# A change to a kernel

A Trainium2 kernel in raw Bass. Each change is traced through the code before it is run; then its result is given, and at the end why.

## The inputs

From the reference program:

~~~python
D_MODEL = 2048
BATCH = 1
SEQ = 256
DEPTH = 2
HEAD_DIM = 128
GRID_W = 64
BLOCK = 128
EPS = 1e-6
A_HEADS = 8
NA_ROWS = 8
NA_COLS = 16
B_Q_HEADS = 8
B_KV_HEADS = 2
AXIAL_THETA = 10000.0
C_Q_HEADS = 12
C_KV_HEADS = 4
C_WINDOW = 128
C_SIDE_BLOCKS = -(-C_WINDOW // BLOCK)
D_DILATIONS = ((128, 1), (512, 4), (2048, 16))
D_GROUPS = len(D_DILATIONS)
D_SLOTS = 4
D_Q_HEADS = D_GROUPS * D_SLOTS
ROPE_THETA = 500000.0
ROPE_DIMS = HEAD_DIM // 4
FFN_HIDDEN = ((-(-8 * D_MODEL // 3)) + 255) // 256 * 256
N_EVEN = (DEPTH + 1) // 2
N_ODD = DEPTH // 2
AB_IN = (3 * A_HEADS + B_Q_HEADS + 2 * B_KV_HEADS) * HEAD_DIM
AB_OUT = (A_HEADS + B_Q_HEADS) * HEAD_DIM
CD_IN = (C_Q_HEADS + 2 * C_KV_HEADS + D_Q_HEADS + 2 * D_SLOTS) * HEAD_DIM
CD_OUT = (C_Q_HEADS + D_SLOTS) * HEAD_DIM
kernel_name = "hybrid_natten_axial_window_dilated_encoder"
_drawn_inputs = setup_inputs
def setup_inputs(seed: int = 0) -> dict:
    key = jax.random.key(seed)
    ks = jax.random.split(key, 20)
    nrm = lambda k, shape, sc: jax.random.normal(k, shape, jnp.float32) * sc
    gain = lambda k, shape: 1.0 + 0.05 * jax.random.normal(k, shape, jnp.float32)
    return {
        "x": nrm(ks[0], (BATCH, SEQ, D_MODEL), 1.0),
        "attn_norm": gain(ks[1], (DEPTH, D_MODEL)),
        "ffn_norm": gain(ks[2], (DEPTH, D_MODEL)),
        "ab_w_in": nrm(ks[3], (N_EVEN, D_MODEL, AB_IN), D_MODEL ** -0.5),
        "ab_w_out": nrm(ks[4], (N_EVEN, AB_OUT, D_MODEL), AB_OUT ** -0.5),
        "a_q_norm": gain(ks[5], (N_EVEN, HEAD_DIM)),
        "a_k_norm": gain(ks[6], (N_EVEN, HEAD_DIM)),
        "a_rpb": nrm(ks[7], (N_EVEN, A_HEADS, 2 * NA_ROWS - 1, 2 * NA_COLS - 1), 0.5),
        "b_q_norm": gain(ks[8], (N_EVEN, HEAD_DIM)),
        "b_k_norm": gain(ks[9], (N_EVEN, HEAD_DIM)),
        "cd_w_in": nrm(ks[10], (N_ODD, D_MODEL, CD_IN), D_MODEL ** -0.5),
        "cd_w_out": nrm(ks[11], (N_ODD, CD_OUT, D_MODEL), CD_OUT ** -0.5),
        "c_q_norm": gain(ks[12], (N_ODD, HEAD_DIM)),
        "c_k_norm": gain(ks[13], (N_ODD, HEAD_DIM)),
        "c_sink": nrm(ks[14], (N_ODD, C_Q_HEADS), 0.5),
        "d_q_norm": gain(ks[15], (N_ODD, HEAD_DIM)),
        "d_k_norm": gain(ks[16], (N_ODD, HEAD_DIM)),
        "w_gate": nrm(ks[17], (DEPTH, D_MODEL, FFN_HIDDEN), D_MODEL ** -0.5),
        "w_up": nrm(ks[18], (DEPTH, D_MODEL, FFN_HIDDEN), D_MODEL ** -0.5),
        "w_down": nrm(ks[19], (DEPTH, FFN_HIDDEN, D_MODEL), FFN_HIDDEN ** -0.5),
    }
def setup_inputs(seed=0):
    import zlib
    import numpy as np
    out = dict(_drawn_inputs(seed))
    spreads = {}
    factors = {'attn_norm': 2.739,
     'a_q_norm': 5.45,
     'a_k_norm': 6.192,
     'b_q_norm': 8.0,
     'b_k_norm': 8.0,
     'c_q_norm': 8.0,
     'c_k_norm': 8.0,
     'c_sink': 8.0,
     'd_q_norm': 8.0,
     'd_k_norm': 8.0}
    for name, (base, spread) in spreads.items():
        noise = np.random.default_rng([zlib.crc32(name.encode()), seed]).standard_normal(out[name].shape)
        drawn = base * np.exp(spread * noise) if base else spread * noise
        out[name] = __import__('jax').numpy.asarray(drawn.astype(out[name].dtype))
    for name, factor in factors.items():
        out[name] = (out[name] * factor).astype(out[name].dtype)
    return out
~~~

## The kernel

This version passes the check below. Parts that the changes do not touch are left out, as marked.

~~~python
from contextlib import ExitStack
import concourse.bass as bass
from concourse import mybir
F32 = mybir.dt.float32
F32R = mybir.dt.float32r
BF16 = mybir.dt.bfloat16
ALU = mybir.AluOpType
ACT = mybir.ActivationFunctionType
AX = mybir.AxisListType
P = 128
SEQ = 256
TOK = SEQ // P
D_MODEL = 2048
FFN = 5632
DH = 128
N = 512
KC = D_MODEL // P
HC = FFN // P
XT = D_MODEL // N
HT = FFN // N
EPS = 1e-6
SCALE = DH ** -0.5
RING = 4
LEAD = RING - 1
UC = 2
KU = KC // UC
DOWN_UNITS = [(k, 2) for k in range(0, 20, 2)] + [(k, 1) for k in range(20, 24)] + [(k, 2) for k in range(24, HC, 2)]
DU = len(DOWN_UNITS)
assert DU % RING == 0 and KU % RING == 0 and sum(n for _, n in DOWN_UNITS) == HC
AB_TILES = [(8, "kv_b", 0), (6, "q_b", 0), (7, "q_b", 4), (0, "q_a", 0), (2, "k_a", 0), (4, "v_a", 0),
            (1, "q_a", 4), (3, "k_a", 4), (5, "v_a", 4)]
CD_TILES = [(8, "k_d", 0), (5, "q_d", 0), (6, "q_d", 4), (7, "q_d", 8), (3, "k_c", 0), (4, "v_c", 0),
            (0, "q_c", 0), (1, "q_c", 4), (2, "q_c", 8), (9, "v_d", 0)]
AB_ITEMS = ([("b", h, 25 + 2 * h, 30 + 2 * h, 32 + 2 * h) for h in range(8)]
            + [("a", h, t, t + 4, t + 6) for h, t in enumerate((48, 50, 52, 54, 72, 73, 74, 75))])
CD_ITEMS = ([("d", s, 41 + 4 * s, 46 + 4 * s, 82 + s) for s in range(4)]
            + [("c", h, t, t + 4, t + (6 if h < 4 else 5)) for h, t in enumerate(
                (65, 67, 69, 71, 73, 74, 75, 76, 81, 82, 83, 84))])
AB_CHUNKS = list(range(8, 16)) + list(range(8))
CD_CHUNKS = list(range(8)) + list(range(12, 16)) + list(range(8, 12))
CHUNK_OF = {"a": 0, "b": 8, "c": 0, "d": 12}
MASK_OF = {"c": 0, "d": 1}
OUT_UNITS = [(n, k) for half in range(2) for n in range(2) for k in range(4 * half, 4 * half + 4)]
OUT_UNITS += [(n, k) for n in range(2, XT) for k in range(KU)]
OUT_END = [max(i for i, (tile, _) in enumerate(OUT_UNITS) if tile == n) for n in range(XT)]
PAIR_UNITS = 2 * KU
# ... lines 47 to 62 left out
        self.finished = finished_before
        self.finish_rank = {}
# ... lines 65 to 82 left out
    def exp_tick(self, n):
        kind, _, at, *_ = self.items[n]
        return at + (3 if kind == "d" else 2)
    def qk_tick(self, p, after):
        return KU * (p + 1) + after
    def tile_of(self, kind, head):
        for p, (_, k, h0) in enumerate(self.tiles):
            if k == kind and h0 <= head < h0 + 4:
                return p
        raise KeyError((kind, head))
def plan():
    ph, u, a, b, f, th = {}, 0, 0, 0, 0, 2 * XT
    mixers = []
    heads = qk = finished = 0
    last_users = {}
    for layer, (tiles, items, chunks) in enumerate(((AB_TILES, AB_ITEMS, AB_CHUNKS), (CD_TILES, CD_ITEMS, CD_CHUNKS))):
# ... lines 99 to 102 left out
        heads, qk, finished = heads + len(items), qk + len(m.qk_tiles), finished + len(m.finish_rank)
# ... lines 104 to 114 left out
    def __init__(self, eng, sem):
        self.eng, self.sem, self.n = eng, sem, 0
    def then(self, ins):
        self.n += 1
        ins.then_inc(self.sem, 1)
        self.eng.wait_ge(self.sem, self.n)
def encoder(nc, x, attn_gain, ffn_gain, ab_w_in, ab_w_out, a_gain, a_bias, b_gain, cd_w_in, cd_w_out,
            cd_gain, cd_gain_rot, sink, w_gate, w_up, w_down, ident, ident16, masks, axial, partial, out):
    ph, mixers, n_units = plan()
    with ExitStack() as ctx:
        def sb(name, shape, dt=F32, c=ctx):
            return c.enter_context(nc.sbuf_tensor(name, shape, dt))
        def sem(name):
            return ctx.enter_context(nc.semaphore(name))
        psum = ctx.enter_context(nc.psum_tensor("psum", [P, 8, N], F32))
        ACC = [psum[:, 0:2, :], psum[:, 2:4, :]]
        SCORES = 2
        TBANK = 5
        OBANK = 7
        sb("front_pad", [P, 480])
        x_res = sb("x_res", [P, TOK, D_MODEL])
        xt_hi = sb("xt_hi", [P, KC, SEQ], F32R)
# ... lines 137 to 142 left out
        turn_sb = sb("turn_sb", [P, 4, SEQ])
        land_sb = sb("land_sb", [P, 4, TOK, 4, 32])
# ... lines 145 to 211 left out
        t_read = [sem("t0_read"), sem("t1_read")]
        turned = sem("turned")
        tile_split = sem("tile_split")
        x_stored = sem("x_stored")
# ... lines 216 to 225 left out
        gain_ready = sem("gain_ready")
        qk_ready = sem("qk_ready")
        l_full = sem("l_full")
        biased = sem("biased")
# ... lines 230 to 238 left out
        def t_bank(f):
            return psum[:, TBANK + f % 2, :].rearrange("p (c t) -> p c t", c=2)
        def wait_read(eng, *fills):
            for f in fills:
                eng.wait_ge(t_read[f % 2], f // 2 + 1)
        def o_bank():
            return psum[:, OBANK, 0:SEQ]
        def heads_of(s, n):
            return s[:, :, 0:n * DH].rearrange("p t (h d) -> p t h d", d=DH)
        def keys_tensor(kind):
            return {"kv_b": kt_b, "k_a": kt_a, "k_c": kt_c, "k_d": kt_d}[kind]
        def query_tile(kind, h0):
            return {"q_b": qt_b, "q_a": qt_a, "q_c": qt_c, "q_d": qt_d}[kind][:, h0 // 4]
        def query(kind, h, tok):
            return {"a": qt_a, "b": qt_b, "c": qt_c, "d": qt_d}[kind][:, h // 4, tok, h % 4, :]
        def keys(kind, h):
            kt = {"a": kt_a, "b": kt_b, "c": kt_c, "d": kt_d}[kind]
            return kt[:, h // 4, :, :, h % 4, :].rearrange("p a t i -> p t a i")
        def pt_of(layer, n):
            if layer == 0:
                return ab_pt[:, n % 2]
            return d_pt[:, n] if n < 4 else cd_pt[:, n % 2]
        def residual_use(layer, name, n):
            p = ph[name, layer]
            if name == "down":
                return 0, n + p["a"]
            return (1, p["b"]) if n == 1 else (0, p["a"] + max(n - 1, 0))
        def residual_units(layer, name, n):
            p = ph[name, layer]
            return p["u"] + (OUT_END[n] + 1 if name == "out" else (n + 1) * DU)
        def wait_residual(eng, layer, name, n):
            pair, use = residual_use(layer, name, n)
            eng.wait_ge(acc_free[pair], use * 2 + 2)
        def turn_count(layer, name, n):
            return n + (ph[name, layer]["th"] - 2 * XT) // 2 + 1
        def split_count(layer, name, half):
            return ph[name, layer]["th"] - 2 * XT + half + 1
        RES = {("out", 0): 0, ("down", 0): XT, ("out", 1): 2 * XT, ("down", 1): 3 * XT}
        LN_OF = {("out", 0): 1, ("down", 0): 2, ("out", 1): 3}
        GAIN_OF = [0, 2, 1, 3]
        w_in = [ab_w_in, cd_w_in]
        w_out = [ab_w_out, cd_w_out]
        CONST, CONST2 = 16, 16 * 8
        block_dram = nc.dram_tensor("block_dram", (P, 4, TOK * 4 * 32), F32, kind="Internal").ap()
        block = ctx.enter_context(nc.Block())
        @block.sync
        def _(sp):
            def load(u, slot, src, c0, n, cols, first=False):
                if not first:
                    sp.wait_ge(lo_ready, u - RING + 1)
                rows = src[c0 * P:(c0 + n) * P, cols].rearrange("(c p) n -> p c n", p=P)
                sp.dma_start(w_raw[:, slot, 0:n, :], rows).then_inc(w_loaded[slot], 16)
            def load_input(j):
                xv = x.rearrange("(t p) n -> p t n", p=P)
                sp.dma_start(x_res[:, :, j * N:(j + 1) * N], xv[:, :, j * N:(j + 1) * N]).then_inc(x_loaded[j], 16)
            def move_qk(layer, v):
                m = mixers[layer]
                for q, p in enumerate(m.qk_tiles):
                    _, kind, h0 = m.tiles[p]
                    run = TOK * 32 * (2 if kind == "kv_b" else 4)
                    at = m.qk_tick(p, 2) + RING + LEAD + 1
                    if v == at:
                        sp.wait_ge(qk_blocks, m.qk0 + q + 1)
                        sp.dma_start(block_dram[:, :, 0:run], turn_sb[:, :, 0:run]).then_inc(blocks_out, 16)
                    if v == at + 1:
                        sp.wait_ge(blocks_out, 16 * (m.qk0 + q + 1))
                        if kind[0] == "q" and m.finish_rank[p]:
                            sp.wait_ge(qk_ready, m.finish_rank[p])
                        dst = land_sb[:] if kind[0] == "q" else keys_tensor(kind)[:, h0 // 4]
                        dst = dst.rearrange("p a t c i -> p a (t c i)")
                        for b in range(4):
                            src = block_dram[:, b, 0:run].rearrange("(a j) x -> j a x", a=4)
                            sp.dma_start(dst[32 * b:32 * b + 32], src).then_inc(qk_landed, 16)
            constants = [(axial_sb[:], axial, const2_loaded), (b_gain_sb[:], b_gain, const2_loaded),
                         (gain_a[:], a_gain, const2_loaded), (sink_sb[:], sink, const2_loaded),
# ... lines 314 to 318 left out
            for layer in range(2):
                m = mixers[layer]
                for p, (col, _, _) in enumerate(m.tiles):
                    for k in range(KU):
# ... lines 323 to 326 left out
                        load(u, k % RING, w_in[layer], UC * k, UC, slice(col * N, col * N + N), first=u < RING)
                        if RING <= u < RING + len(constants) // 2:
                            for dst, src, loaded in constants[2 * (u - RING):2 * (u - RING) + 2]:
                                sp.dma_start(dst, src).then_inc(loaded, 16)
                for i, (n, k) in enumerate(OUT_UNITS):
                    move_qk(layer, KU * len(m.tiles) + i)
                    load(ph["out", layer]["u"] + i, i % RING, w_out[layer], m.chunks[UC * k], UC,
                         slice(n * N, n * N + N))
# ... lines 335 to 343 left out
        def _(pe):
            def unit(u, slot, hi, lo, chunks, pair, use, first, last):
                pe.wait_ge(lo_ready, u + 1)
                for tok in range(TOK):
# ... lines 348 to 350 left out
                    for c, chunk in enumerate(chunks):
                        acc = ACC[pair][:, tok, :]
                        nc.tensor.matmul(acc, hi[:, chunk, ts], w_hi[:, slot, c, :], start=first and c == 0, stop=False)
                        nc.tensor.matmul(acc, hi[:, chunk, ts], w_lo[:, slot, c, :], start=False, stop=False)
                        end = last and c == len(chunks) - 1
                        mm = nc.tensor.matmul(acc, lo[:, chunk, ts], w_hi[:, slot, c, :], start=False, stop=end)
                    if last and tok == 0:
                        mm.then_inc(acc_done[pair], 1)
                mm.then_inc(unit_used, 1)
            def use_positive(use, tok):
                return not isinstance(use, int) or use > 0
            def wait_t_free(f):
                if f >= 2:
                    wait_read(pe, f - 2)
            def transposes(src, bank):
                for c in range(2):
                    for tok in range(TOK):
                        mm = nc.tensor.transpose(t_bank(bank)[:, c, tok * P:tok * P + P], src(c, tok), ident_sb[:])
                mm.then_inc(t_full, 1)
            def attention(layer, t):
                m = mixers[layer]
                for n, (kind, h, _, at, _) in enumerate(m.items):
                    if t == at:
                        f = m.fill["p", n]
                        pe.wait_ge(probs_ready, m.head0 + n + 1)
                        pe.wait_ge(t_read[0], XT + f)
                        slot = 0 if kind == "d" else n % 3
                        transposes(lambda kt, qt: probs[:, slot, qt, kt * P:kt * P + P], 0)
                for n in m.pv:
                    kind, h, _, _, at = m.items[n]
                    if t == at:
                        r = m.pv_rank[n]
                        pe.wait_ge(t_read[0], XT + m.fill["p", n] + 1)
                        vt = {"a": v_a, "b": v_b, "c": v_c, "d": v_d}[kind]
                        vh = {"a": h, "b": h // 4, "c": h // 3, "d": h}[kind]
                        vp = {"a": m.tile_of("v_a", h) if kind == "a" else 0, "b": 0,
                              "c": m.v_tiles[0], "d": m.v_tiles[-1]}[kind]
                        pe.wait_ge(acc_free[0], TOK * (ph["in", layer]["a"] + vp + 1))
                        if m.head0 + r:
                            pe.wait_ge(ot_ready, m.head0 + r)
                        for kt in range(TOK):
                            mm = nc.tensor.matmul(o_bank(), vt[:, kt, vh * DH:vh * DH + DH],
                                                  pt_of(layer, n)[:, kt, :], start=kt == 0, stop=kt == TOK - 1)
                        mm.then_inc(o_full, 1)
                for n, (kind, h, at, *_) in enumerate(m.items):
                    if t == at:
                        need = {"a": ("k_a", h), "b": ("q_b", h), "c": ("q_c", h), "d": ("q_d", 8 + h)}[kind]
                        p = m.tile_of(*need)
                        pe.wait_ge(qk_ready, m.finish_rank[p] + 1)
                        if kind in "cd" and n in (0, 4):
                            pe.wait_ge(const2_loaded, CONST2)
                        for what, count in m.bank_waits[n].items():
                            pe.wait_ge({"biased": biased, "exp_done": exp_done}[what], count)
                        for g, b in enumerate(m.banks[n]):
                            qh = 4 * g + h
                            kh = {"a": h, "b": h // 4, "c": h // 3, "d": h}[kind]
                            for tok in range(TOK):
                                dst = psum[:, SCORES + b, tok * SEQ:tok * SEQ + SEQ]
                                if kind in "cd":
                                    nc.tensor.matmul(dst, ident16_sb[:], mask_sb[:, MASK_OF[kind] + g, tok, :],
                                                     start=True, stop=False)
                                mm = nc.tensor.matmul(dst, query(kind, qh, tok), keys(kind, kh),
                                                      start=kind in "ab", stop=True)
                        mm.then_inc(l_full, 1)
            def input_transposes(j):
                pe.wait_ge(x_loaded[j], 16)
                for half in range(2):
                    wait_t_free(2 * j + half)
                    transposes(lambda c, tok: x_res[:, tok, (4 * j + 2 * half + c) * P:(4 * j + 2 * half + c + 1) * P],
                               half)
            pe.wait_ge(ident_loaded, 16)
            input_transposes(0)
            for layer in range(2):
                m, pi, po, pu, pd = mixers[layer], *(ph[s, layer] for s in ("in", "out", "up", "down"))
                for p in range(len(m.tiles)):
                    for k in range(KU):
                        t = KU * p + k
                        if layer == 0 and p == 0 and k % 2 == 0 and k // 2 + 1 < XT:
                            input_transposes(k // 2 + 1)
                        if p == 0:
                            if layer == 0:
                                wait_read(pe, k)
                            else:
                                pe.wait_ge(tile_split, split_count(0, "down", k))
                        unit(pi["u"] + t, k % RING, xt_hi, xt_lo, (2 * k, 2 * k + 1), 0, pi["a"] + p, k == 0, k == KU - 1)
                        attention(layer, t)
                for i, (n, k) in enumerate(OUT_UNITS):
# ... lines 438 to 443 left out
                    if i < PAIR_UNITS:
                        attention(layer, KU * len(m.tiles) + i)
                def up_tile(i, first):
                    for half in range(2):
                        for k in range(KU):
                            if first and half == 0:
                                pe.wait_ge(tile_split, split_count(layer, "out", k))
                            unit(i * (2 * KU) + (pu["u"] + half * KU + k), k % RING, xt_hi, xt_lo, (2 * k, 2 * k + 1),
                                 half, i + (pu["a"] if half == 0 else pu["b"]), k == 0, k == KU - 1)
                up_tile(0, True)
                with pe.Fori(0, HT - 1) as j:
                    up_tile(j + 1, False)
                def down_tile(n, first):
                    for k, (c0, nch) in enumerate(DOWN_UNITS):
                        if first:
                            pe.wait_ge(tile_split, split_count(layer, "up", (c0 + nch - 1) // 2))
                        unit(n * DU + (pd["u"] + k), k % RING, ht_hi, ht_lo, range(c0, c0 + nch), 0, n + pd["a"],
                             k == 0, k == DU - 1)
# ... lines 462 to 465 left out
        def _(act):
            def split(u, slot, n=UC, ring_full=True):
                act.wait_ge(w_loaded[slot], loads(u, slot))
                if ring_full:
                    act.wait_ge(unit_used, u - RING + 1)
                nc.scalar.activation(w_hi[:, slot, 0:n, :], w_raw[:, slot, 0:n, :], ACT.Copy).then_inc(hi_ready, 1)
            def loads(u, slot):
                if isinstance(u, int):
                    return 16 * (u // RING + 1)
                return u * (16 // RING) + 16 - (16 // RING) * slot
            def tok_done(pair, tok, uses, units):
                if tok == 0:
                    act.wait_ge(acc_done[pair], uses)
                else:
                    act.wait_ge(unit_used, units)
            def fill_to_xt(f_count, bank, chunk, gain, gain_col):
                act.wait_ge(t_full, f_count)
                for c in range(2):
                    ins = nc.scalar.activation(chunk_of(xt_hi, chunk, c), t_bank(bank)[:, c, :], ACT.Copy,
                                               scale=gain_of(gain, gain_col, c))
                ins.then_inc(t_hi, 1)
            def chunk_of(t, chunk, c):
                return t[:, bass.ds(chunk + c, 1), :].rearrange("p c t -> p (c t)")
            def gain_of(gain, col, c):
                return gain_x[:, gain, bass.ds(col + c, 1)]
            def residual_ssq(layer, name, n):
                wait_residual(act, layer, name, n)
                act.wait_ge(ssq_done, n + XT * LN_OF[name, layer])
                for tok in range(TOK):
                    ins = nc.scalar.activation(stage[2][:, tok, :], stage[0][:, tok, :], ACT.Square,
                                               accum_out=ssq[:, tok, bass.ds(n, 1)])
                ins.then_inc(ssq_done, 1)
            def residual_hi(layer, name, n):
                gain = GAIN_OF[LN_OF[name, layer]]
                act.wait_ge(turned, turn_count(layer, name, n))
                for half in range(2):
                    for c in range(2):
                        ins = nc.scalar.activation(chunk_of(xt_hi, n * 4 + 2 * half, c), turn_sb[:, 2 * half + c, :],
                                                   ACT.Copy, scale=gain_of(gain, n * 4 + 2 * half, c))
                    ins.then_inc(t_hi, 1)
            def store(n):
                dst = out.rearrange("(t p) n -> p t n", p=P)
                for tok in range(TOK):
                    act.wait_ge(acc_free[0], n * 2 + (2 * ph["down", 1]["a"] + tok + 1))
                    act.dma_start(dst[:, tok, bass.ds(n * N, N)], stage[0][:, tok, :]).then_inc(stored, 16)
            def silu(layer, i):
                pu = ph["up", layer]
                for tok in range(TOK):
                    tok_done(0, tok, i + (pu["a"] + 1), i * (2 * KU) + (pu["u"] + KU))
                    ins = nc.scalar.activation(stage[0][:, tok, :], ACC[0][:, tok, :], ACT.Silu,
                                               scale=rstd[:, 2 * layer + 1, tok:tok + 1])
                    ins.then_inc(acc_free[0], 1)
            def hidden_hi(layer, i):
                act.wait_ge(turned, turn_count(layer, "up", i))
                for half in range(2):
                    nc.scalar.activation(ht_hi[:, bass.ds(i * 4 + 2 * half, 2), :], turn_sb[:, 2 * half:2 * half + 2, :],
                                         ACT.Copy).then_inc(t_hi, 1)
            def evacuate(layer, p):
                m, pi = mixers[layer], ph["in", layer]
                _, kind, h0 = m.tiles[p]
                if p == 0:
                    act.wait_ge(rstd_ready, 2 * layer + 1)
# ... lines 528 to 530 left out
                for tok in range(TOK):
# ... lines 532 to 534 left out
                    if kind == "kv_b":
                        nc.scalar.activation(v_b[:, tok, :], acc[:, 2 * DH:], ACT.Copy, scale=scale)
                        nc.scalar.activation(stage[0][:, tok, 0:2 * DH], acc[:, 0:2 * DH], ACT.Copy,
                                             scale=scale).then_inc(acc_free[0], 1)
                    elif kind[0] == "v":
                        dst = {"v_a": v_a, "v_c": v_c, "v_d": v_d}[kind][:, tok, h0 * DH:h0 * DH + N]
                        nc.scalar.activation(dst, acc, ACT.Copy, scale=scale).then_inc(acc_free[0], 1)
                    else:
                        nc.scalar.activation(stage[0][:, tok, :], acc, ACT.Copy, scale=scale).then_inc(acc_free[0], 1)
            def attention(layer, t):
                m = mixers[layer]
                for n in m.pv:
                    kind, h, _, _, at = m.items[n]
                    if t == at + 1:
                        r = m.pv_rank[n]
                        act.wait_ge(o_full, m.head0 + r + 1)
                        nc.scalar.activation(ht_hi[:, CHUNK_OF[kind] + h, :], o_bank(),
                                             ACT.Copy).then_inc(ot_hi_ready, 1)
                for q, p in enumerate(m.qk_tiles):
                    _, kind, h0 = m.tiles[p]
                    cols = 2 * DH if kind == "kv_b" else N
                    if t == m.qk_tick(p, 0):
                        act.wait_ge(acc_free[0], 2 * (ph["in", layer]["a"] + p + 1))
                        nc.scalar.activation(stage[1][:, :, 0:cols], stage[0][:, :, 0:cols],
                                             ACT.Square).then_inc(sq_ready, 1)
                    if t == m.qk_tick(p, 8 if kind[-1] != "a" else 7) and p in m.finish_rank:
                        act.wait_ge(qk_landed, 64 * (m.qk0 + q + 1))
                        if kind != "k_a":
                            dst = query_tile(kind, h0).rearrange("p t c (a i) -> p (t c) a i", a=4)
                            src = land_sb[:].rearrange("p a t c i -> p (t c) a i")
                            nc.scalar.activation(dst, src, ACT.Copy).then_inc(qk_ready, 1)
                            continue
                        tile = kt_a[:, h0 // 4].rearrange("p a t c i -> p (a t c i)")
                        if h0 == 0:
                            act.wait_ge(const2_loaded, CONST2)
                            nc.scalar.activation(gain_qk[:], gain_a[:, 0:1], ACT.Copy,
                                                 scale=gain_a[:, 1:2]).then_inc(gain_ready, 1)
                            act.wait_ge(gain_ready, 1)
                        nc.scalar.activation(tile, tile, ACT.Copy, scale=gain_qk[:]).then_inc(qk_ready, 1)
                for n, (kind, h, _, at, _) in enumerate(m.items):
                    if t == at + 1:
                        f = m.fill["p", n]
                        act.wait_ge(t_full, 2 * XT + f + 1)
                        if kind != "d" and n >= (2 if layer == 0 else 6):
                            act.wait_ge(o_full, m.head0 + m.pv_rank[n - 2] + 1)
                        nc.scalar.activation(pt_of(layer, n), t_bank(0), ACT.Copy).then_inc(t_read[0], 1)
                for n, (kind, h, at, *_) in enumerate(m.items):
                    if t == m.exp_tick(n):
                        act.wait_ge(negmax_ready, m.head0 + n + 1)
                        banks = m.banks[n]
                        s = n % 4
                        for tok in range(TOK):
                            bias, den = negmax[:, s, tok:tok + 1], denom[:, s, tok:tok + 1]
                            if kind == "d":
                                src = psum[:, SCORES:SCORES + 3, tok * SEQ:tok * SEQ + SEQ]
                                ins = nc.scalar.activation(probs[:, :, tok, :], src, ACT.Exp, bias=bias, scale=SCALE,
                                                           accum_out=den)
                            elif kind == "a":
                                ins = nc.scalar.activation(probs[:, n % 3, tok, :], logit_sb[:, n % 2, tok, :], ACT.Exp,
                                                           bias=bias, accum_out=den)
                            else:
                                src = psum[:, SCORES + banks[0], tok * SEQ:tok * SEQ + SEQ]
                                ins = nc.scalar.activation(probs[:, n % 3, tok, :], src, ACT.Exp, bias=bias, scale=SCALE,
                                                           accum_out=den)
                        if kind == "c":
                            ins = nc.scalar.activation(sinkexp[:, s, :], negmax[:, s, :], ACT.Exp, bias=sink_sb[:, h:h + 1])
                        ins.then_inc(exp_done, 1)
                        if kind == "a" and h + 2 < 8:
                            act.dma_start(bias_sb[:, h % 2], a_bias[h + 2]).then_inc(bias_loaded[h % 2], 16)
# ... lines 604 to 606 left out
            def input_hi(j):
                for half in range(2):
                    fill_to_xt(2 * j + half + 1, half, 4 * j + 2 * half, 0, 4 * j + 2 * half)
            def input_ssq(j):
                act.wait_ge(x_loaded[j], 16)
                if j:
                    act.wait_ge(ssq_done, j)
                for tok in range(TOK):
                    ins = nc.scalar.activation(stage[2][:, tok, :], x_res[:, tok, j * N:(j + 1) * N], ACT.Square,
                                               accum_out=ssq[:, tok, j:j + 1])
                ins.then_inc(ssq_done, 1)
            for layer in range(2):
                m, pi, po, pu, pd = mixers[layer], *(ph[s, layer] for s in ("in", "out", "up", "down"))
                for p in range(len(m.tiles)):
                    for k in range(KU):
                        u = pi["u"] + KU * p + k
                        if k == LEAD and p:
                            evacuate(layer, p - 1)
                        if layer == 0 and p == 0 and k % 2 == 0:
                            input_hi(k // 2)
                        split(u, k % RING, ring_full=u >= RING)
                        if layer == 0 and p == 0 and k % 2 == 1:
                            input_ssq(k // 2)
                        attention(layer, KU * p + k - LEAD)
                        if layer == 1 and p == 0 and k == LEAD + 3:
                            residual_hi(0, "down", XT - 1)
                        if layer == 1 and p == 0 and k == LEAD + 2:
                            residual_ssq(0, "down", XT - 1)
                            act.wait_ge(unit_used, pi["u"])
                            act.dma_start(partial_sb[:], partial).then_inc(cd_const_loaded, 16)
                            act.dma_start(cd_gain_sb[:], cd_gain).then_inc(cd_const_loaded, 16)
                for i in range(len(OUT_UNITS)):
                    if i == LEAD:
                        evacuate(layer, len(m.tiles) - 1)
                    split(po["u"] + i, i % RING)
                    if i < PAIR_UNITS:
                        attention(layer, KU * len(m.tiles) + i - LEAD)
                    for n in range(XT - 1):
                        if i == OUT_END[n] + (5 if n == 0 else 7):
                            residual_hi(layer, "out", n)
                        if i == OUT_END[n] + 6:
                            residual_ssq(layer, "out", n)
                def up_tile(i, first):
                    for half in range(2):
                        for k in range(KU):
                            if half == 1 and k == LEAD:
                                if first:
                                    act.wait_ge(rstd_ready, 2 * layer + 2)
                                    act.wait_ge(x_stored, RES["down", layer] + 1)
                                silu(layer, i)
                            split(i * (2 * KU) + (pu["u"] + half * KU + k), k % RING)
                            if first and half == 0 and k == LEAD + 2:
                                residual_ssq(layer, "out", XT - 1)
                            if first and half == 0 and k == LEAD + 3:
                                residual_hi(layer, "out", XT - 1)
                            if not first and half == 0 and k == LEAD + 3:
                                hidden_hi(layer, i - 1)
                up_tile(0, True)
                with act.Fori(0, HT - 1) as j:
                    up_tile(j + 1, False)
                def down_tile(n, first):
                    for k, (_, nch) in enumerate(DOWN_UNITS):
                        split(n * DU + (pd["u"] + k), k % RING, nch)
                        if first:
                            if k == LEAD + 3:
                                hidden_hi(layer, HT - 1)
                        elif layer == 0:
                            if k == LEAD + 2:
                                residual_ssq(layer, "down", n - 1)
                            if k == LEAD + 3:
                                residual_hi(layer, "down", n - 1)
                        elif k == LEAD + 1:
                            store(n - 1)
                down_tile(0, True)
# ... lines 681 to 685 left out
        def _(dve):
            step = Steps(dve, dve_step)
            def split(u, slot, n=UC):
                dve.wait_ge(hi_ready, u + 1)
                nc.vector.tensor_tensor(w_lo[:, slot, 0:n, :], w_raw[:, slot, 0:n, :],
                                        w_hi[:, slot, 0:n, :].bitcast(F32), ALU.subtract).then_inc(lo_ready, 1)
            def tok_done(pair, tok, uses, units):
                if tok == 0:
                    dve.wait_ge(acc_done[pair], uses)
                else:
                    dve.wait_ge(unit_used, units)
            def fill_to_xt(hi_count, bank, chunk, gain, gain_col):
                dve.wait_ge(t_hi, hi_count)
                for c in range(2):
                    hi = xt_hi[:, bass.ds(chunk + c, 1), :].rearrange("p c t -> p (c t)")
                    lo = xt_lo[:, bass.ds(chunk + c, 1), :].rearrange("p c t -> p (c t)")
                    ins = nc.vector.scalar_tensor_tensor(out=lo, in0=t_bank(bank)[:, c, :],
                                                         scalar=gain_x[:, gain, bass.ds(gain_col + c, 1)],
                                                         in1=hi.bitcast(F32), op0=ALU.mult, op1=ALU.subtract)
                ins.then_inc(t_read[bank], 1)
            def residual_add(layer, name, n):
                if (name, layer) == ("down", 1):
                    dve.wait_ge(x_stored, RES[name, layer] + 1)
                    dve.wait_ge(stored, n * (16 * TOK) + 16 * TOK)
                else:
                    dve.wait_ge(x_stored, n + (RES[name, layer] + 1))
                    dve.wait_ge(ssq_done, n + XT * LN_OF[name, layer])
                pair, use = residual_use(layer, name, n)
                for tok in range(TOK):
                    tok_done(pair, tok, use + 1, residual_units(layer, name, n))
                    ins = nc.vector.tensor_tensor(stage[0][:, tok, :], ACC[pair][:, tok, :],
                                                  x_res[:, tok, bass.ds(n * N, N)], ALU.add)
                    ins.then_inc(acc_free[pair], 1)
            def turn(layer, name, n, q):
                if q == 0:
                    dve.wait_ge(t_hi, n * 2 + ph[name, layer]["th"])
                    if name == "up":
                        dve.wait_ge(acc_free[1], n * 2 + (2 * ph[name, layer]["b"] + 2))
                    else:
                        wait_residual(dve, layer, name, n)
                    if name == "out":
                        dve.wait_ge(qk_landed, 64 * (mixers[layer].qk0 + len(mixers[layer].qk_tiles)))
                src = stage[1 if name == "up" else 0][:].rearrange("p t (c r j) -> p r c t j", c=4, r=4)
                dst = turn_sb[:].rearrange("p c (t q i) -> p q c t i", t=TOK, q=4)
                for r in range(4):
                    ins = nc.vector.transpose(dst[32 * r:32 * r + 32, q], src[32 * q:32 * q + 32, r])
                if q == 3:
                    ins.then_inc(turned, 1)
            def residual_lo(layer, name, n):
                gain = GAIN_OF[LN_OF[name, layer]]
                dve.wait_ge(turned, turn_count(layer, name, n))
                for half in range(2):
                    dve.wait_ge(t_hi, n * 2 + (ph[name, layer]["th"] + half + 1))
                    for c in range(2):
                        hi = xt_hi[:, bass.ds(n * 4 + 2 * half + c, 1), :].rearrange("p c t -> p (c t)")
                        lo = xt_lo[:, bass.ds(n * 4 + 2 * half + c, 1), :].rearrange("p c t -> p (c t)")
                        ins = nc.vector.scalar_tensor_tensor(out=lo, in0=turn_sb[:, 2 * half + c, :],
                                                             scalar=gain_x[:, gain, bass.ds(n * 4 + 2 * half + c, 1)],
                                                             in1=hi.bitcast(F32), op0=ALU.mult, op1=ALU.subtract)
                    ins.then_inc(tile_split, 1)
            def mean_square(ln):
                dve.wait_ge(ssq_done, XT * (ln + 1))
                nc.vector.tensor_reduce(msq[:], ssq[:], AX.X, ALU.add).then_inc(msq_ready, 1)
            def hidden(layer, i):
                pu = ph["up", layer]
                dve.wait_ge(acc_free[0], i * 2 + (2 * pu["a"] + 2))
                for tok in range(TOK):
                    tok_done(1, tok, i + (pu["b"] + 1), (i + 1) * (2 * KU) + pu["u"])
                    ins = nc.vector.scalar_tensor_tensor(out=stage[1][:, tok, :], in0=ACC[1][:, tok, :],
                                                         scalar=rstd[:, 2 * layer + 1, tok:tok + 1],
                                                         in1=stage[0][:, tok, :], op0=ALU.mult, op1=ALU.mult)
                    ins.then_inc(acc_free[1], 1)
            def hidden_lo(layer, i):
                dve.wait_ge(turned, turn_count(layer, "up", i))
                for half in range(2):
                    dve.wait_ge(t_hi, i * 2 + (ph["up", layer]["th"] + half + 1))
                    cs = bass.ds(i * 4 + 2 * half, 2)
                    ins = nc.vector.tensor_tensor(ht_lo[:, cs, :], turn_sb[:, 2 * half:2 * half + 2, :],
                                                  ht_hi[:, cs, :].bitcast(F32), ALU.subtract)
                    ins.then_inc(tile_split, 1)
            def rotate_axial(which):
# ... lines 767 to 770 left out
                for tok in range(TOK):
                    for s in range(2):
                        pair = "p h (a s j) -> p h a s j"
                        dst = n0[:, tok].rearrange(pair, a=2, s=2)[:, :, :, s, :]
                        src = n2[:, tok].rearrange(pair, a=2, s=2)[:, :, :, 1 - s, :]
                        sin = axial_sb[:, 2 * which + 1, tok].rearrange("p (a s j) -> p a s j", a=2, s=2)[:, :, s, :]
                        ins = nc.vector.tensor_tensor(dst, src, sin.unsqueeze(1).broadcast_to([P, nh, 2, DH // 4]),
                                                      ALU.mult)
                step.then(ins)
# ... lines 780 to 793 left out
            def blocks(layer, q, kind):
                m = mixers[layer]
                dve.wait_ge(qk_normed, m.qk0 + q + 1)
                if m.qk0 + q:
                    dve.wait_ge(qk_landed, 64 * (m.qk0 + q))
                if kind == "kv_b":
                    for tok in range(TOK):
                        dst = turn_sb[:, :, 64 * tok:64 * tok + 64].rearrange("p b (c i) -> p c b i", c=2)
                        ins = nc.vector.transpose(dst, stage[0][:, tok, 0:2 * DH].rearrange("p (c b j) -> p c b j", c=2, b=4))
                else:
                    src = stage[2 if kind in ("q_a", "k_a") else 0]
                    dst = turn_sb[:].rearrange("p b (g i) -> p g b i", g=TOK * 4)
                    ins = nc.vector.transpose(dst, src[:].rearrange("p t (c b j) -> p (t c) b j", c=4, b=4))
                ins.then_inc(qk_blocks, 1)
            def attention(layer, t):
                m = mixers[layer]
                for n in m.pv:
                    kind, h, _, _, at = m.items[n]
# ... lines 812 to 887 left out
            def input_lo(j):
                for half in range(2):
                    fill_to_xt(2 * j + half + 1, half, 4 * j + 2 * half, 0, 4 * j + 2 * half)
            for layer in range(2):
                m, pi, po, pu, pd = mixers[layer], *(ph[s, layer] for s in ("in", "out", "up", "down"))
                for p in range(len(m.tiles)):
                    for k in range(KU):
                        if layer == 1 and p == 0 and k == LEAD - 1:
# ... lines 896 to 902 left out
                        if layer == 1 and p == 0 and LEAD - 1 <= k < LEAD + 3:
                            turn(0, "down", XT - 1, k - LEAD + 1)
                        if layer == 0 and p == 1 and k == 0:
                            dve.wait_ge(const2_loaded, CONST2)
                            step.then(nc.vector.tensor_scalar(neg_sink[:], sink_sb[:], -1.0, None, ALU.mult))
                            g = b_gain_sb[:].unsqueeze(2).broadcast_to([P, 4, TOK, DH])
                            step.then(nc.vector.tensor_tensor(axial_sb[:], axial_sb[:], g, ALU.mult))
                        if layer == 1 and p == 0 and k == LEAD + 3:
                            residual_lo(0, "down", XT - 1)
                            mean_square(2)
                        if layer == 1 and p == 0 and k == LEAD + 4:
                            dve.wait_ge(cd_const_loaded, 32)
                            g = cd_rot_sb[:].rearrange("p w k d -> p (w k) d").unsqueeze(2).broadcast_to([P, 8, TOK, 32])
                            tab = partial_sb[:].rearrange("p w k t d -> p (w k) t d")
                            step.then(nc.vector.tensor_tensor(tab, tab, g, ALU.mult))
                for i in range(len(OUT_UNITS)):
                    for n in range(XT - 1):
                        if i == OUT_END[n] + LEAD:
                            residual_add(layer, "out", n)
                    split(po["u"] + i, i % RING)
                    if i < PAIR_UNITS:
                        attention(layer, KU * len(m.tiles) + i - LEAD)
                    for n in range(XT - 1):
                        late = i - OUT_END[n] - LEAD
                        if n == 0 and 0 <= late < 2:
                            turn(layer, "out", n, 2 * late)
                            turn(layer, "out", n, 2 * late + 1)
                        elif n and 0 <= late < 4:
                            turn(layer, "out", n, late)
                        if late == (3 if n == 0 else 5):
                            residual_lo(layer, "out", n)
                def up_tile(i, first):
                    for half in range(2):
                        for k in range(KU):
                            if half == 0 and k == LEAD - 1:
                                if first:
                                    residual_add(layer, "out", XT - 1)
                                else:
                                    hidden(layer, i - 1)
                            split(i * (2 * KU) + (pu["u"] + half * KU + k), k % RING)
                            if half == 0 and LEAD - 1 <= k < LEAD + 3:
                                if first:
                                    turn(layer, "out", XT - 1, k - LEAD + 1)
                                else:
                                    turn(layer, "up", i - 1, k - LEAD + 1)
                            if half == 0 and k == LEAD + 4 and not first:
                                hidden_lo(layer, i - 1)
                            if first and half == 0 and k == LEAD + 3:
                                residual_lo(layer, "out", XT - 1)
                                mean_square(2 * layer + 1)
                up_tile(0, True)
                with dve.Fori(0, HT - 1) as j:
                    up_tile(j + 1, False)
                def down_tile(n, first):
                    for k, (_, nch) in enumerate(DOWN_UNITS):
# ... lines 958 to 963 left out
                        if LEAD - 1 <= k < LEAD + 3:
                            if first:
                                turn(layer, "up", HT - 1, k - LEAD + 1)
                            elif layer == 0:
                                turn(layer, "down", n - 1, k - LEAD + 1)
                        if k == LEAD + 4:
                            if first:
                                hidden_lo(layer, HT - 1)
                            elif layer == 0:
                                residual_lo(layer, "down", n - 1)
                down_tile(0, True)
# ... lines 975 to 978 left out
        def _(pool):
# ... lines 980 to 983 left out
            def norm_rstd(ln):
                pool.wait_ge(msq_ready, ln + 1)
                step.then(nc.gpsimd.tensor_scalar(msq_eps[:], msq[:], 1.0 / D_MODEL, EPS, ALU.mult, ALU.add))
                nc.gpsimd.tensor_tensor(rstd[:, ln], msq_eps[:], minus_half[:, 0:TOK], ALU.pow).then_inc(rstd_ready, 1)
            def head_rstds(layer):
                m = mixers[layer]
                for q in range(len(m.qk_tiles)):
                    nh = 2 if m.tiles[m.qk_tiles[q]][1] == "kv_b" else 4
                    for tok in range(TOK):
                        pool.wait_ge(hssq_ready, TOK * (m.qk0 + q) + tok + 1)
                        step.then(nc.gpsimd.tensor_scalar(head_eps[:, tok, 0:nh], head_ssq[:, tok, 0:nh], 1.0 / DH, EPS,
                                                          ALU.mult, ALU.add))
                        nc.gpsimd.tensor_tensor(head_rstd[:, tok, 0:nh], head_eps[:, tok, 0:nh], minus_half[:, 0:nh],
                                                ALU.pow).then_inc(hrstd_ready, 1)
            def keep_residual(layer, name):
                if name == "out":
                    for n in range(XT):
                        wait_residual(pool, layer, name, n)
                        nc.gpsimd.tensor_copy(x_res[:, :, n * N:n * N + N], stage[0][:]).then_inc(x_stored, 1)
                    return
                with pool.Fori(0, XT) as n:
                    wait_residual(pool, layer, name, n)
                    nc.gpsimd.tensor_copy(x_res[:, :, bass.ds(n * N, N)], stage[0][:]).then_inc(x_stored, 1)
# ... lines 1007 to 1015 left out
def rope_tables(pos, dims, theta):
    import numpy as np
    half = dims // 2
    inv = np.exp((-np.log(theta) * np.arange(half) * (2.0 / dims))).astype(np.float32)
    ang = (pos.astype(np.float32)[:, None] * inv[None, :]).astype(np.float32).astype(np.float64)
    cos, sin = np.cos(ang), np.sin(ang)
    return (np.concatenate([cos, cos], 1).astype(np.float32), np.concatenate([-sin, sin], 1).astype(np.float32))
def kernel(**inputs):
    import numpy as np
# ... lines 1025 to 1030 left out
    def bcast(v):
        return np.ascontiguousarray(np.broadcast_to(v[None], (P,) + v.shape))
    def by_partition(t):
        return np.ascontiguousarray(np.moveaxis(t.reshape(TOK, P, *t.shape[1:]), 0, 1))
    r, c = pos // cols, pos % cols
    start_r = np.clip(r - kr // 2, 0, rows_n - kr)
# ... lines 1037 to 1076 left out
    for name, v in arrays.items():
        feeds[f"in_{name}"] = np.ascontiguousarray(v)
        args.append(nc.dram_tensor(f"in_{name}", v.shape, mb.dt.from_np(v.dtype), kind="ExternalInput").ap())
    out = nc.dram_tensor("out", (SEQ, D_MODEL), mb.dt.float32, kind="ExternalOutput").ap()
# ... lines 1081 to 1084 left out
~~~

## The check

Each version is built for the chip and then run in the instruction-level simulator with its race detector on. The run must end, and the outputs must be finite and agree with the reference within bounds. A version can fail by a data race, a semaphore race, a deadlock, NaN or inf, wrong values, a read of memory that it has not written, or a refusal by the build. The simulator fills memory that was never written with NaN and refuses most reads of bytes that still belong to an earlier tile.

## Change 1, to the kernel above

~~~diff
--- before.py
+++ after.py
@@ -269,6 +269,10 @@
         def wait_residual(eng, layer, name, n):
             pair, use = residual_use(layer, name, n)
             eng.wait_ge(acc_free[pair], use * 2 + 2)
+        def turn_tile(name, n):
+            if name == "out" and isinstance(n, int) and n == 0:
+                return land_sb[:].rearrange("p a t c i -> p (a t c i)").rearrange("p (c s) -> p c s", c=4)
+            return turn_sb[:]
         def turn_count(layer, name, n):
             return n + (ph[name, layer]["th"] - 2 * XT) // 2 + 1
         def split_count(layer, name, half):
@@ -500,7 +504,7 @@
                 act.wait_ge(turned, turn_count(layer, name, n))
                 for half in range(2):
                     for c in range(2):
-                        ins = nc.scalar.activation(chunk_of(xt_hi, n * 4 + 2 * half, c), turn_sb[:, 2 * half + c, :],
+                        ins = nc.scalar.activation(chunk_of(xt_hi, n * 4 + 2 * half, c), turn_tile(name, n)[:, 2 * half + c, :],
                                                    ACT.Copy, scale=gain_of(gain, n * 4 + 2 * half, c))
                     ins.then_inc(t_hi, 1)
             def store(n):
@@ -642,7 +646,7 @@
                     if i < PAIR_UNITS:
                         attention(layer, KU * len(m.tiles) + i - LEAD)
                     for n in range(XT - 1):
-                        if i == OUT_END[n] + (5 if n == 0 else 7):
+                        if i == OUT_END[n] + 7:
                             residual_hi(layer, "out", n)
                         if i == OUT_END[n] + 6:
                             residual_ssq(layer, "out", n)
@@ -725,8 +729,9 @@
                         wait_residual(dve, layer, name, n)
                     if name == "out":
                         dve.wait_ge(qk_landed, 64 * (mixers[layer].qk0 + len(mixers[layer].qk_tiles)))
+                        dve.wait_ge(qk_ready, mixers[layer].finished + len(mixers[layer].finish_rank))
                 src = stage[1 if name == "up" else 0][:].rearrange("p t (c r j) -> p r c t j", c=4, r=4)
-                dst = turn_sb[:].rearrange("p c (t q i) -> p q c t i", t=TOK, q=4)
+                dst = turn_tile(name, n).rearrange("p c (t q i) -> p q c t i", t=TOK, q=4)
                 for r in range(4):
                     ins = nc.vector.transpose(dst[32 * r:32 * r + 32, q], src[32 * q:32 * q + 32, r])
                 if q == 3:
@@ -739,7 +744,7 @@
                     for c in range(2):
                         hi = xt_hi[:, bass.ds(n * 4 + 2 * half + c, 1), :].rearrange("p c t -> p (c t)")
                         lo = xt_lo[:, bass.ds(n * 4 + 2 * half + c, 1), :].rearrange("p c t -> p (c t)")
-                        ins = nc.vector.scalar_tensor_tensor(out=lo, in0=turn_sb[:, 2 * half + c, :],
+                        ins = nc.vector.scalar_tensor_tensor(out=lo, in0=turn_tile(name, n)[:, 2 * half + c, :],
                                                              scalar=gain_x[:, gain, bass.ds(n * 4 + 2 * half + c, 1)],
                                                              in1=hi.bitcast(F32), op0=ALU.mult, op1=ALU.subtract)
                     ins.then_inc(tile_split, 1)
@@ -924,12 +929,9 @@
                         attention(layer, KU * len(m.tiles) + i - LEAD)
                     for n in range(XT - 1):
                         late = i - OUT_END[n] - LEAD
-                        if n == 0 and 0 <= late < 2:
-                            turn(layer, "out", n, 2 * late)
-                            turn(layer, "out", n, 2 * late + 1)
-                        elif n and 0 <= late < 4:
+                        if 0 <= late < 4:
                             turn(layer, "out", n, late)
-                        if late == (3 if n == 0 else 5):
+                        if late == 5:
                             residual_lo(layer, "out", n)
                 def up_tile(i, first):
                     for half in range(2):
~~~

### Trace

1. The hunks in order.
- New helper `turn_tile(name, n)`: for name "out" with Python int 0 it gives a four-row view of `land_sb`, otherwise `turn_sb[:]`.
- ACT `residual_hi` reads `turn_tile`.
- ACT schedule: `residual_hi` of out tile 0 moves from `OUT_END[0] + 5` to `+ 7`.
- DVE `turn`: for "out", q = 0 gains a wait on `qk_ready`, and the destination becomes `turn_tile`.
- DVE `residual_lo` reads `turn_tile`.
- DVE schedule: tile 0 turns one q per unit at late 0 to 3 (was two per unit), and lo moves from late 3 to late 5.

2. Shapes. `land_sb` is `[P, 4, TOK, 4, 32]`, which is 4·2·4·32 = 1024 fp32 per partition. `turn_sb` is `[P, 4, SEQ]`, also 1024. Merging to `(a t c i)` is dense, and `c=4` leaves s = 256. The later split `(t q i)` is 2·4·32 = 256. Both default to F32, so the DVE transpose, the ACT copy and `scalar_tensor_tensor` keep their dtypes, partitions and memory. Nothing is allocated. In "up" and "down" the name differs, so every call gets `turn_sb`. The "out" calls all use Python ints, so writer, hi reader and lo reader agree on the buffer.

3. Times. `OUT_UNITS` gives units 0-3 and 8-11 to tile 0, 4-7 and 12-15 to tile 1, 16-23 to tile 2 and 24-31 to tile 3. Hence `OUT_END` = [11, 15, 23, 31]. On DVE: add(0) before split 14, turn(0) q0..q3 after splits 14, 15, 16, 17, add(1) before split 18, turn(1) at 18 to 21, lo(0) at 19, lo(1) at 23. On ACT: ssq(0) at 17, hi(0) at 18, ssq(1) at 21, hi(1) at 22.

4. Can the landing DMAs still be writing `land_sb` when turn(0) starts? The kept `dve.wait_ge(qk_landed, 64 * (qk0 + len(qk_tiles)))` asks for every landing of this layer: four DMAs of 16 per tile. The Trainium skill's DMA page says only a full count proves that data landed, and that DMAs in flight on one semaphore can mix their counts. Here the wait is for the total of all issued, so no later DMA can fill in. Next-layer landings cannot be among them, since they need later DVE `blocks`. Closed.

5. Can ACT still be reading `land_sb`? Its reader is `nc.scalar.activation(dst, src, ACT.Copy).then_inc(qk_ready, 1)`. The added wait asks for `finished + len(finish_rank)`. `plan` accumulates `finished` by `len(m.finish_rank)`, and PE waits on `qk_ready` at `finish_rank[p] + 1` with no base added, so the ranks are cumulative. ACT increments once per qk tile in `finish_rank`. From the printed finish paths the expected sets are four q tiles and two k_a tiles in layer 0, and six q tiles in layer 1, giving 6 and 12. The line filling `finish_rank` is left out. The printed `self.finished = finished_before` makes the sum the layer's final total, provided no omitted line alters that attribute. On that reading, reaching the total needs every read completed.

6. Does that new wait deadlock? Layer 0's last finish is p = 7, k_a: tick 8·8 + 7 = 71, reached on ACT at t = 72 + i - 3, so i = 2. Layer 1's last is p = 8, q_c: tick 8·9 + 8 = 80 = 80 + i - 3, so i = 3. Its landing is at SP tick 8p + 19 = 83, so SP i = 3. DVE waits only after split 14, and none of these needs anything of DVE past that point. Closed.

7. Tile 1's turn needs `t_hi` at `n * 2 + th`, that is th + 2, which means hi(0) is complete. That hi is now later, at ACT i = 18. Could it form a cycle with DVE at 18?
- ACT split(18) needs `unit_used` through unit 14, whose lo came from DVE split 14.
- hi(0) needs `turned`, given at DVE 17.
- ssq(0) at ACT 17 needs only add(0), at DVE 14, and older ssq counts.
- DVE add(1) before split 18 needs ssq(0) and the Pool's copy of tile 0, both independent of DVE 18.
- DVE then passes split 18 once ACT has issued it, and turn(1) waits for hi(0), which ACT issues right after split 18.
No cycle.

8. Does lo(0) at DVE 19 read overwritten bytes? turn(1) q0 and q1 have run or run beside it, but they write `turn_sb`; lo(0) reads `land_sb`. This is where the separate buffer matters. It also waits `turned` and `t_hi` at th + 1 and th + 2, both met by hi(0), so the same-engine read after write has its semaphore, as the Trainium skill's VectorE page requires.

9. Source bytes of the spread turn: q0..q3 read `stage[0]` at units 14 to 17. The next residual writer is add(1) before 18, behind them on the in-order DVE queue. ACT's last evacuation in this phase is at i = 3. The attention lines on DVE are partly left out; the printed qk moves end by about unit 3, and nothing printed writes `stage[0]` at 15 to 17.

10. `turn_sb` before turn(1): earlier readers are the block-out DMAs. Their completion precedes the landings through `blocks_out`, and the `qk_landed` wait remains at each q = 0. Hi reads of older phases are covered by the `t_hi` wait; older lo reads are on DVE itself and followed by awaited `tile_split` increments. For turn(2) at 26, hi(1) is at 22 and lo(1) at 23.

11. Next use of `land_sb`: layer 1's first q landing follows layer 1 `blocks`. Before that, PE's up phase waits `tile_split` for lo(0), and lo(0) waited for ACT's hi reads. The unit chain carries that order through to the new blocks and their DMA. Layer 1's own turn(0) again waits for its landings and finishes.

12. Counters. `turned` still rises once per tile in tile order, at 17 then 21. `t_hi` rises at 18 then 22, `tile_split` at 19 then 23. Up's k = 0 waits for lo(0), which comes well before out ends. `xt_hi` is written later than before, after its in-phase reads. The out-phase operand lines are left out, but a later write before the up phase does not move the guarded first read.

13. Weighing: the riskiest new access is turn(0) writing `land_sb` over query data that ACT may still be copying. `dve.wait_ge(qk_ready, ...)` closes it, together with the kept `qk_landed` wait. The residual doubt is the omitted construction of `finish_rank` and any unseen user of `land_sb`. The printed lines show no race, cycle or changed arithmetic, so the forecast is a pass.

Verdict before the run: it passes the check (chance of passing: 88 in 100).

### Result

The version failed with a data race.

~~~text
RaceCondition: Single-core race (core 0)
WRITE(stage0) without proper synchronization with prior op READ(stage0) which is DVE instruction #272, but this WRITE is only synchronized with DVE instructions through #271.
Prior Instruction I-9928 : DVE StreamTranspose out=[dt.float32@land_sb_set+32:[[1024, 32], [128, 8], [1, 32]]] in=[dt.float32@stage0_set+32768:[[1024, 32], [128, 4], [512, 2], [1, 32]]] 
Current Instruction I-9947 : DVE TensorTensor wait:S[acc1_done]>=1 out=[dt.float32@stage0_set:[[1024, 128], [1, 512]]] in=[dt.float32@psum_set+1024:[[4096, 128], [1, 512]], dt.float32@x_res_set+512:[[4096, 128], [1, 512]]] op=AluOpType.add  update:S[acc1_free]++1
~~~

## Trying a fix

The current instruction is the token 0 add of out tile 1 (`wait:S[acc1_done]>=1`, `x_res_set+512`) writing `stage0`. The prior one, DVE #272, is tile 0's first q = 1 transpose: it reads `stage0` at 32768 = 32·1024 and writes `land_sb` at +32. It follows split 15. `acc1_done` proves units through 15, so DVE only through that split, #271. Quarters 1 to 3 stay unproven. Before the change, `residual_hi` of tile 0 waited for `turned` at ACT 16, and the `ssq_done` increment at 17 carried that to the add. Moving hi to `OUT_END[n] + 7` broke this; spreading the turn exposed it. DVE queue order is not completion. The add needs the preceding tile's `turned`; waiting in `residual_add` keeps both schedules. Tiles 2 and 3 are ordered by later unit completions, but take the same wait.

~~~diff
--- before.py
+++ after.py
@@ -715,4 +715,6 @@
                     dve.wait_ge(x_stored, n + (RES[name, layer] + 1))
                     dve.wait_ge(ssq_done, n + XT * LN_OF[name, layer])
+                    if name == "out" and n:
+                        dve.wait_ge(turned, turn_count(layer, name, n - 1))
                 pair, use = residual_use(layer, name, n)
                 for tok in range(TOK):
~~~

The new wait asks for all four quarters of the preceding tile before `stage0` is rewritten. For tile 1 the last transpose follows split 17 and the add precedes split 18, so the increment is already in the queue and no cycle arises; tiles 2 and 3 are looser. `turn_count` at n - 1 matches the counts used by hi and lo. No memory is added. The left-out users of `land_sb` and the omitted `finish_rank` construction remain the main risk. Chance of passing: 91 in 100.

The patched version passed the check.

The run confirms that a wait on `turned` before the add cures the fault, both new schedules kept; the patched version was not run on a chip. For tiles 2 and 3 the wait repeats order they have. "spreading the turn exposed it" is false: unspread, with lo still moved to late 5, quarters 2 and 3 after split 15 would be unproven too. The cause takes the out phase's left-out PE lines as read.

## Why change 1 failed

The deciding rule, which the message applies, is that DVE queue order does not order a later write after an earlier read; a wait that reaches the read's completion, or an explicit drain, has to stand between them. Before the change, the ACT queue supplied that order: `residual_hi` held the wait on `turned`, and the increment behind it reached the add; DVE's own `residual_lo` of tile 0, then at late 3, supplied it too by its wait on `turned`, and moved behind the add with late 5. The Trainium skill's VectorE page measures stale same-engine reads after writes, not this write after read, so harm on a chip is unclear (not run).

The trace in hindsight. Step 9 went wrong: "The next residual writer is add(1) before 18, behind them on the in-order DVE queue." Issue order was taken as completion order, and no semaphore was named. Listing the waits of `residual_add` for n = 1 (`x_stored`, `ssq_done`, `acc_done[1]`, and `unit_used` for token 1) and asking what each proves about `turned` would have shown the gap. Step 7 held the clue: it found that "ssq(0) at ACT 17 needs only add(0)", and used this only to exclude a cycle. The moved `OUT_END[n] + 7` was checked for deadlock, never for the order it had been supplying. Step 13 therefore ranked the `land_sb` write as the riskiest access and left the `stage[0]` reuse out; its claim that "The printed lines show no race" is false. The counts in step 3 are right, and the patched version passed with the `land_sb` accesses of steps 4, 5, 8 and 11 as the change left them.

To carry over. When a wait-carrying instruction moves past a semaphore increment on its own engine, list every waiter of that increment and check which orders it had been receiving through the moved wait. Here a same-engine overwrite of a buffer lost such a chain and also the wait on `turned` in DVE's own `residual_lo`, and DVE queue order did not replace them for the checker.
